# Two-layer transformer with top-k attention, convolution, spatial gating and feed-forward

A Trainium2 kernel in raw Bass, and a series of changes to it. Each change is traced through the code, then its result is given.

The kernel keeps the residual `x` in SBUF and runs `DEPTH` = 2 layers in a hardware loop on each of the five queues. The sync queue streams weight strips into the single buffer `w_raw`; the scalar engine rounds each strip into `w_hi`, GpSimd writes the remainder to `w_lo`, and the tensor engine forms three products per strip in PSUM. The vector engine does norms, rotation, the threshold search for the `TOPK` keys, the attention maxima and the gated additions, while the scalar engine evaluates activations and the feed-forward runs in four groups. Each semaphore is wrapped in a `Signal`, whose `at(l, n)` gives the count after n increments of layer l, shifted by `first` where a start increment is made. Those counts, the `drain` calls on the vector and scalar queues and the program order of each queue order the buffers.

## The inputs

The reference program's inputs, by name, type and shape:

~~~text
x_prompt: float32 [1, 1024, 1024]
x_sample: float32 [1, 32, 1024]
cache_k: float32 [2, 1, 2048, 2, 64]
cache_v: float32 [2, 1, 2048, 2, 64]
cache_kidx: float32 [2, 1, 2048, 64]
state_conv: float32 [2, 1, 30, 256]
c_prompt: float32 [1, 1024]
c_sample: float32 [1, 1024]
w_ada: float32 [2, 1024, 6144]
b_ada: float32 [2, 6144]
g_norm1: float32 [2, 1024]
g_norm2: float32 [2, 1024]
w_in: float32 [2, 1024, 2116]
w_spatial: float32 [2, 4, 128, 128]
b_spatial: float32 [2, 4, 128]
w_dw: float32 [2, 31, 256]
b_dw: float32 [2, 256]
g_cnorm: float32 [2, 256]
w_out: float32 [2, 1024, 1024]
w_gate: float32 [2, 1024, 2816]
w_up: float32 [2, 1024, 2816]
w_down: float32 [2, 2816, 1024]
g_final: float32 [1024]
~~~

## The kernel

This version passes the check below. Parts that the changes do not touch are left out, as marked.

~~~python
from contextlib import ExitStack
import numpy as np
import concourse.bass as bass
from concourse import mybir
ALU = mybir.AluOpType
ACT = mybir.ActivationFunctionType
AX = mybir.AxisListType
F32 = mybir.dt.float32
F32R = mybir.dt.float32r
BF16 = mybir.dt.bfloat16
U32 = mybir.dt.uint32
P = 128
D = 1024
KD = D // P
SEQ, DEC, PAST = 1024, 32, 2048
TOK = SEQ + DEC
NT, TW = 3, TOK // 3
DEPTH = 2
HD = 64
QB = SEQ // P
FF = 22
GROUPS = (6, 5, 6, 5)
TOPK = 256
EPS = 1e-6
CW = 31
HPW = CW - 1 + SEQ + CW - 1 + DEC
CYW = HPW - (CW - 1)
BIG = 1e30
LOWEST = -3e38
SAMPLE_KEYS = PAST + DEC
SEARCHED = list(range(2, QB))
WIDTHS = [(i + 1) * P for i in SEARCHED] + [SAMPLE_KEYS]
SC_AT = [sum(WIDTHS[:n]) for n in range(len(WIDTHS) + 1)]
NSRCH = len(WIDTHS)
BITS = 31
N_DOTS = 4 * sum(-(-w // 512) for w in WIDTHS[:-1])
N_ST = QB * (QB + 1)
N_SST = 2 * (PAST // P + 1)
(S_KIW, S_QI0, S_QI1, S_K, S_V, S_Q0, S_Q1, S_Q2, S_Q3, S_CA0, S_CA1, S_CG0, S_CG1,
 S_AV0, S_AV1, S_AU0, S_AU1) = range(17)
IN_STRIPS = 17
SPILLED = {S_CA0: 0, S_CA1: 1, S_CG0: 2, S_CG1: 3, S_AV0: 4, S_AV1: 5, S_AU0: 6, S_AU1: 7}
OUT_STRIPS = 8
ROTATED = [S_KIW, S_QI0, S_QI1, S_K, S_Q0, S_Q1, S_Q2, S_Q3]
COPIED = [S_V] + sorted(SPILLED)
FIRST_OUT = IN_STRIPS
FIRST_FF = FIRST_OUT + OUT_STRIPS
STRIPS = FIRST_FF + 2 * FF + len(GROUPS) * KD
SEARCH_AFTER = {S_Q1: 2, S_Q2: 2, S_Q3: 3, S_CA0: 3, S_CA1: 3, S_CG0: 3, S_CG1: 3, S_AV0: 3,
                S_AV1: 3, S_AU0: 3, S_AU1: 3}
assert sum(SEARCH_AFTER.values()) == BITS
V_G1, V_G2, V_BADA, V_BDW, V_GCN, V_WDW, V_BS = 0, 8, 16, 64, 66, 68, 130
V_COLS = 386
C_ID, C_ONES, C_MEAN, C_WK, C_GF, C_NSD = 0, P, 2 * P, 3 * P, 3 * P + 2 * NSRCH, 3 * P + 2 * NSRCH + 8
C_COLS = C_NSD + P
TILE = TOK * 4
CYB = -(-CYW * 4 // 32) * 32
class Signal:
    def __init__(self, sem, per_layer, first=0):
        self.sem, self.per_layer, self.first = sem, per_layer, first
    def at(self, l, n):
        return l * self.per_layer + (n + self.first)
def build(nc, a, o):
    a, o = dict(a), dict(o)
    with ExitStack() as ctx:
        def signal(name, per_layer, first=0):
            return Signal(ctx.enter_context(nc.semaphore(name)), per_layer, first)
        base = nc.sbuf_base + (-nc.sbuf_base) % 64
        end = nc.sbuf_usable_end
        def place(name, off, shape, dt):
            size = int(np.prod(shape[1:])) * (2 if dt == BF16 else 4)
            assert base + off + size <= end, (name, base + off + size - end)
            return nc.alloc_sbuf_tensor_at(name, shape, dt, offset=base + off)
        X_O = 0
        H_O = X_O + KD * TILE
        RING_O = H_O + 2 * KD * TILE
        R_O = RING_O + 5 * 4096
        x = place("x", X_O, [P, KD, TOK], F32)
        h_hi = place("h_hi", H_O, [P, KD, TOK], F32R)
        h_lo = place("h_lo", H_O + KD * TILE, [P, KD, TOK], F32R)
        mix = place("mix", H_O, [P, KD, TOK], F32)
        W_O = H_O + KD * TILE
        vaug = place("vaug", W_O, [P, QB + 1, 2, P], F32)
        PT_O = W_O + (QB + 1) * 2 * P * 4
        probs = [place(f"probs{s}", PT_O + s * 2048, [P, 512], F32) for s in range(3)]
        vnat = place("vnat", PT_O, [P, QB + 1, P], F32)
        HP_O = PT_O + 3 * 2048
        hp = place("hp", HP_O, [P, 2, HPW], F32)
        CT_O = HP_O + 2 * HPW * 4
        ctmp = [place(f"ctmp{s}", CT_O + s * CYB, [P, CYW], F32) for s in range(2)]
        wsp = place("wsp", CT_O + CYB, [P, 4, P], F32)
        assert CT_O + 2 * CYB <= RING_O
        w_raw = place("w_raw", RING_O, [P, KD, P], F32)
        w_hi = [place(f"w_hi{s}", RING_O + 4096 * (1 + s), [P, KD, P], F32R) for s in range(2)]
# ... lines 95 to 102 left out
        SC_O = R_O + 9 * TILE
# ... lines 104 to 106 left out
        Z_O = SC_O + SC_AT[-1] * 4
# ... lines 108 to 113 left out
        CS_O = Z_O + 2 * CYB
# ... lines 115 to 131 left out
        def small(name, shape, dt):
            t = place(name, at[0], shape, dt)
            at[0] += int(np.prod(shape[1:])) * (2 if dt == BF16 else 4)
            at[0] += -at[0] % 32
            return t
# ... lines 137 to 163 left out
        ps = ctx.enter_context(nc.psum_tensor("ps", [P, 8, 512], F32))
# ... lines 165 to 167 left out
        def tiles3(bank):
            return ps[:, bank:bank + NT, 0:TW]
        def as3(ap):
            return ap.rearrange("p (a b) -> p a b", a=NT)
        DMA = 16
# ... lines 173 to 175 left out
        cond_ready = signal("cond_ready", 0)
        vec_loaded = signal("vec_loaded", DMA)
        rot_loaded = signal("rot_loaded", DMA)
        wsp_loaded = signal("wsp_loaded", DMA)
        wsp_masked = signal("wsp_masked", 1)
        ada_loaded = [signal(f"ada_loaded{s}", 12 * DMA) for s in range(4)]
        ada_used = signal("ada_used", 48)
        mod_ready = signal("mod_ready", 1)
        sq_ready = signal("sq_ready", 2 * KD)
        sq_taken = signal("sq_taken", 2 * KD)
        sumsq_ready = signal("sumsq_ready", 2)
        rms_summed = signal("rms_summed", 2)
        std_ready = signal("std_ready", 2)
        xn_ready = signal("xn_ready", 2 * KD)
        h_hi_ready = signal("h_hi_ready", 2 * KD)
        h_ready = signal("h_ready", 2 * KD)
        w_loaded = signal("w_loaded", STRIPS * DMA)
        w_hi_ready = signal("w_hi_ready", STRIPS)
        w_ready = signal("w_ready", STRIPS)
        w_used = signal("w_used", STRIPS)
        z_rot = signal("z_rot", len(ROTATED))
        z_act = signal("z_act", len(COPIED))
        spilled = [signal(f"spilled{s}", 4 * DMA) for s in range(2)]
        wi_rows = signal("wi_rows", 1)
        wi_turned = signal("wi_turned", 1)
        wi_ready = signal("wi_ready", 1)
        idx_rot = signal("idx_rot", 3)
        kv_rot = signal("kv_rot", 5)
        ki_twice = signal("ki_twice", DMA)
        ki_stored = signal("ki_stored", DMA)
        kv_stored = signal("kv_stored", 2 * DMA)
        dots_ready = signal("dots_ready", N_DOTS + 5)
        relu_ready = signal("relu_ready", N_DOTS + 5)
        relu_taken = signal("relu_taken", N_DOTS)
        kic_loaded = signal("kic_loaded", 8 * DMA)
        samp_sum = signal("samp_sum", 5)
        samp_taken = signal("samp_taken", 5)
        sel_ready = signal("sel_ready", 1)
# ... lines 214 to 231 left out
        sp_taken = signal("sp_taken", 2)
        v_turned = signal("v_turned", 1)
        v_ones = signal("v_ones", 1)
        v_ready = signal("v_ready", 1)
        s_ready = signal("s_ready", 8 * QB)
        s_taken = signal("s_taken", 8 * QB)
        nm_ready = signal("nm_ready", QB + 1)
        st_ready = signal("st_ready", N_ST + N_SST)
        p_ready = signal("p_ready", N_ST + N_SST)
        pv_used = signal("pv_used", N_ST + N_SST)
        o_taken = signal("o_taken", QB + 1)
        kv_cached = signal("kv_cached", 3 * DMA)
        ss_ready = signal("ss_ready", 10)
        ss_taken = signal("ss_taken", 10)
        c_ready = signal("c_ready", 2)
        m_hi_ready = signal("m_hi_ready", KD)
        m_ready = signal("m_ready", KD)
        x_mixed = signal("x_mixed", KD)
        silu_ready = signal("silu_ready", FF)
        act_ready = signal("act_ready", FF)
        a_hi_ready = signal("a_hi_ready", FF)
        a_ready = signal("a_ready", FF)
        x_fed = signal("x_fed", len(GROUPS) * KD, 1)
        carried = signal("carried", 0)
        y_stored = [signal(f"y_stored{s}", 0) for s in range(2)]
        block = ctx.enter_context(nc.Block())
        G_STRIP = [FIRST_FF + 2 * sum(GROUPS[:g]) + g * KD for g in range(len(GROUPS))]
        G_BLOCK = [sum(GROUPS[:g]) for g in range(len(GROUPS))]
        DOTS = [(n, i, c, min(512, (i + 1) * P - c), h) for n, i in enumerate(SEARCHED)
                for c in range(0, (i + 1) * P, 512) for h in range(4)]
        assert len(DOTS) == N_DOTS
        samp_chunks = [(c, min(512, SAMPLE_KEYS - c)) for c in range(0, SAMPLE_KEYS, 512)]
        def settle(eng):
            eng.sem_inc(carried.sem, 1)
        def strip_bank(j):
            return 3 * (j % 2) if j < FIRST_OUT else 3 * ((j - FIRST_OUT) % 2)
        @block.sync
        def _(sp):
# ... lines 270 to 272 left out
            with sp.Fori(0, DEPTH) as l:
                def load_strip(j, src, nk=KD):
                    sp.wait_ge(w_ready.sem, w_ready.at(l, j))
                    settle(sp)
                    sp.dma_start(w_raw[:, 0:nk, :], src).then_inc(w_loaded.sem, 16)
                sp.wait_ge(x_fed.sem, x_fed.at(l, 0))
                settle(sp)
                sp.dma_start(vec[:], a["vec"][l]).then_inc(vec_loaded.sem, 16)
                sp.dma_start(cossin[:], a["cossin"]).then_inc(rot_loaded.sem, 16)
                for m in range(48):
                    if m >= 4:
                        sp.wait_ge(ada_used.sem, ada_used.at(l, m - 3))
                        settle(sp)
                    sp.dma_start(w_ada[m % 4][:], a["w_ada"][l, m]).then_inc(ada_loaded[m % 4].sem, 16)
                for j in range(IN_STRIPS):
                    load_strip(j, a["w_in"][l, j])
                    if j == S_K:
                        sp.wait_ge(idx_rot.sem, idx_rot.at(l, 1))
                        sp.dma_start(ki[64:128, :], ki[0:64, :]).then_inc(ki_twice.sem, 16)
                        settle(sp)
                        sp.dma_start(o["ki"][l], ki[0:64, :]).then_inc(ki_stored.sem, 16)
                    if j == S_Q2:
                        sp.wait_ge(kv_rot.sem, kv_rot.at(l, 1))
                        settle(sp)
                        sp.dma_start(o["k"][l], k[:]).then_inc(kv_stored.sem, 16)
                        for c in range(4):
                            if c >= 1:
                                sp.wait_ge(samp_taken.sem, samp_taken.at(l, c))
                                settle(sp)
                            for e in range(2):
                                sp.dma_start(kic[64 * e:64 * e + 64, :], a["kidx"][l, :, 512 * c:512 * c + 512])\
                                    .then_inc(kic_loaded.sem, 16)
                    if j - 2 in SPILLED:
                        sp.wait_ge(z_act.sem, z_act.at(l, 1 + COPIED.index(j - 2)))
                        sp.dma_start(a["spill"][SPILLED[j - 2]], stage[j % 2][:]).then_inc(spilled[j % 2].sem, 16)
                load_strip(FIRST_OUT, a["w_out"][l, 0])
                for j in (S_AU0, S_AU1):
                    sp.wait_ge(z_act.sem, z_act.at(l, 1 + COPIED.index(j)))
                    sp.dma_start(a["spill"][SPILLED[j]], stage[j % 2][:]).then_inc(spilled[j % 2].sem, 16)
                settle(sp)
                sp.dma_start(o["v"][l], vT[:]).then_inc(kv_stored.sem, 16)
                sp.wait_ge(w_used.sem, w_used.at(l, IN_STRIPS))
                settle(sp)
                sp.dma_start(wsp[:], a["wsp"][l]).then_inc(wsp_loaded.sem, 16)
                for s in range(2):
                    sp.wait_ge(spilled[s].sem, spilled[s].at(l, 4 * 16))
                    settle(sp)
                sp.wait_ge(kv_rot.sem, kv_rot.at(l, 5))
                sp.dma_start(gv[:], a["spill"][4:6].rearrange("m p t -> p m t")).then_inc(gv_loaded.sem, 16)
                sp.dma_start(mix[:, 2:4, :], a["spill"][6:8].rearrange("m p t -> p m t")).then_inc(gu_loaded.sem, 16)
                for m in range(2):
                    sp.dma_start(hp[:, m, CW - 1:CW - 1 + SEQ], a["spill"][m, :, 0:SEQ]).then_inc(conv_loaded.sem, 16)
                    sp.dma_start(hp[:, m, HPW - DEC:HPW], a["spill"][m, :, SEQ:TOK]).then_inc(conv_loaded.sem, 16)
                    sp.dma_start(hp[:, m, CW - 1 + SEQ:HPW - DEC], a["state"][l, :, m]).then_inc(conv_loaded.sem, 16)
                sp.dma_start(mix[:, 6:8, :], a["spill"][2:4].rearrange("m p t -> p m t")).then_inc(conv_loaded.sem, 16)
                sp.wait_ge(st_done.sem, st_done.at(l, 2))
                settle(sp)
                sp.dma_start(o["av"][l], gv[:, :, SEQ:TOK]).then_inc(av_stored.sem, 16)
                sp.wait_ge(hp_ready.sem, hp_ready.at(l, 1))
                settle(sp)
                sp.dma_start(o["cp"][l], hp[:, :, SEQ:SEQ + CW - 1]).then_inc(conv_stored.sem, 16)
                sp.dma_start(o["cs"][l], hp[:, :, HPW - CW + 1:HPW]).then_inc(conv_stored.sem, 16)
                sp.wait_ge(sel_ready.sem, sel_ready.at(l, 1))
                settle(sp)
                sp.dma_start(kcache[:], a["kcache"][l]).then_inc(kv_cached.sem, 16)
                sp.wait_ge(v_ones.sem, v_ones.at(l, 1))
                settle(sp)
                for n in range(2):
                    sp.dma_start(vcache[:, :, n, 0:HD], a["vcache"][l, :, :, n]).then_inc(kv_cached.sem, 16)
# ... lines 342 to 357 left out
        def _(pool):
            with pool.Fori(0, DEPTH) as l:
                def split_lo(j, slot):
                    pool.wait_ge(w_hi_ready.sem, w_hi_ready.at(l, j + 1))
                    nc.gpsimd.tensor_tensor(w_lo[slot][:], w_raw[:], w_hi[slot][:].bitcast(F32), ALU.subtract)\
                        .then_inc(w_ready.sem, 1)
                for j in range(IN_STRIPS):
                    split_lo(j, j % 2)
                split_lo(FIRST_OUT, 0)
                pool.wait_ge(w_used.sem, w_used.at(l, IN_STRIPS))
                pool.wait_ge(wsp_loaded.sem, wsp_loaded.at(l, 16))
                settle(pool)
                nc.gpsimd.affine_select(out=wsp[:], in_=wsp[:], compare_op=ALU.is_ge, fill=0.0, base=0,
                                        pattern=[[0, 4], [1, P]], channel_multiplier=-1).then_inc(wsp_masked.sem, 1)
                nc.gpsimd.memset(hp[:, :, 0:CW - 1], 0.0)
                nc.gpsimd.memset(vaug[:, :, :, HD:P], 1.0)
                pool.wait_ge(sel_ready.sem, sel_ready.at(l, 1))
                settle(pool)
                nc.gpsimd.memset(vcache[:, :, :, HD:P], 1.0).then_inc(v_ones.sem, 1)
                pool.wait_ge(gate_sig.sem, gate_sig.at(l, 1))
# ... lines 378 to 393 left out
        def _(act):
# ... lines 395 to 422 left out
            def split_hi(l, j, slot, after_ada=False):
                act.wait_ge(w_loaded.sem, w_loaded.at(l, (j + 1) * 16))
                if after_ada:
                    act.wait_ge(ada_used.sem, ada_used.at(l, 48))
                elif isinstance(j, int) and j == FIRST_OUT:
                    act.wait_ge(w_used.sem, w_used.at(l, j))
                else:
                    act.wait_ge(w_used.sem, w_used.at(l, j - 1))
                nc.scalar.copy(w_hi[slot][:], w_raw[:]).then_inc(w_hi_ready.sem, 1)
            act.wait_ge(const_loaded.sem, 32)
# ... lines 433 to 435 left out
            with act.Fori(0, DEPTH) as l:
                act.wait_ge(x_fed.sem, x_fed.at(l, 0))
                norm(l, 0)
                split_hi(l, 1, 1)
                n_dots = 0
                def relu_step(n, bank, w, src_w=None):
                    act.wait_ge(dots_ready.sem, dots_ready.at(l, n + 1))
                    if 2 <= n < N_DOTS + 2:
                        act.wait_ge(relu_taken.sem, relu_taken.at(l, min(n - 1, N_DOTS)))
                    nc.scalar.activation(relu[n % 2][:, 0:w], ps[:, bank, 0:w], ACT.Relu).then_inc(relu_ready.sem, 1)
                for j in range(IN_STRIPS):
                    bank = strip_bank(j)
                    if j == S_KIW:
                        act.wait_ge(w_used.sem, w_used.at(l, j + 1))
                        nc.scalar.copy(as3(wiT[64:68, :]), ps[64:68, bank:bank + NT, 0:TW]).then_inc(wi_rows.sem, 1)
                    if j in COPIED:
                        act.wait_ge(w_used.sem, w_used.at(l, j + 1))
                        if j == S_V:
                            dst, func = vT, ACT.Copy
# ... lines 455 to 475 left out
                def standardize(s, src, tmp, bank, width):
                    act.wait_ge(st_cent.sem, st_cent.at(l, s + 1))
                    nc.scalar.activation(tmp, src, ACT.Square).then_inc(st_sq.sem, 1)
                    act.wait_ge(st_var.sem, st_var.at(l, s + 1))
                    nc.scalar.activation(tmp.rearrange("p (a b) -> p a b", a=NT), ps[:, bank:bank + NT, 0:width // NT],
                                         ACT.Sqrt, bias=eps[:, 0:1]).then_inc(st_std.sem, 1)
# ... lines 482 to 497 left out
                def tap():
                    m, t = taps.pop(0)
                    wt = vec[:, V_WDW + CW * m + t:V_WDW + CW * m + t + 1]
                    if t == 0:
                        nc.scalar.activation(cy[:, m, :], hp[:, m, 0:CYW], ACT.Identity,
                                             bias=vec[:, V_BDW + m:V_BDW + m + 1], scale=wt).then_inc(tap_ready.sem, 1)
                        return
                    n = (CW - 1) * m + t
                    if n > 2:
                        act.wait_ge(tap_added.sem, tap_added.at(l, n - 2))
                    nc.scalar.mul(ctmp[t % 2][:], hp[:, m, t:t + CYW], wt).then_inc(tap_ready.sem, 1)
# ... lines 509 to 544 left out
                for g, nf in enumerate(GROUPS):
                    with act.Fori(0, nf) as f:
                        j = f * 2 + G_STRIP[g]
                        act.wait_ge(w_used.sem, w_used.at(l, j + 1))
                        act.wait_ge(act_ready.sem, act_ready.at(l, f + G_BLOCK[g]))
                        nc.scalar.activation(as3(silu[:]), tiles3(0), ACT.Silu).then_inc(silu_ready.sem, 1)
                        split_hi(l, j + 2, 0)
                        act.wait_ge(act_ready.sem, act_ready.at(l, f + (G_BLOCK[g] + 1)))
                        act.wait_ge(x_fed.sem, x_fed.at(l, KD * g))
                        nc.scalar.copy(a_hi[:, f, :], act_f[:]).then_inc(a_hi_ready.sem, 1)
                        split_hi(l, j + 3, 1)
                    last_group = g == len(GROUPS) - 1
                    with act.Fori(0, KD // 2 - (1 if last_group else 0)) as d:
                        for e in range(2):
                            split_hi(l, d * 2 + (G_STRIP[g] + 2 * nf + 2 + e), e)
            act.wait_ge(x_fed.sem, x_fed.at(DEPTH, 0))
            norm(DEPTH, 0, final=True)
        @block.tensor
        def _(pe):
            def rms(l, which):
                pe.wait_ge(sumsq_ready.sem, sumsq_ready.at(l, which + 1))
                for t in range(NT):
                    last = nc.tensor.matmul(ps[:, 3 + t, 0:TW], ones, sumsq[:, t * TW:(t + 1) * TW],
                                            start=True, stop=True)
                last.then_inc(rms_summed.sem, 1)
            def strip(l, j, slot, bank, nk, hi, lo, k_ready=None):
                pe.wait_ge(w_ready.sem, w_ready.at(l, j + 1))
                for kk in range(nk):
                    if k_ready is not None:
                        pe.wait_ge(k_ready[0].sem, k_ready[0].at(l, k_ready[1] + kk + 1))
                    for p, (wt, mv) in enumerate(((w_hi, hi), (w_hi, lo), (w_lo, hi))):
                        for t in range(NT):
                            last = nc.tensor.matmul(ps[:, bank + t, 0:TW], wt[slot][:, kk, :],
                                                    mv[:, kk, t * TW:(t + 1) * TW],
                                                    start=(kk == 0 and p == 0), stop=(kk == nk - 1 and p == 2))
                last.then_inc(w_used.sem, 1)
            pe.wait_ge(const_loaded.sem, 32)
            pe.wait_ge(cond_ready.sem, 1)
            pe.wait_ge(consts_made.sem, 1)
            with pe.Fori(0, DEPTH) as l:
# ... lines 585 to 637 left out
                def standardize(s, src, tmp, bank, width):
                    w = width // NT
                    for t in range(NT):
                        last = nc.tensor.matmul(ps[:, bank + t, 0:w], mean_w, src[:, t * w:(t + 1) * w], start=True, stop=True)
                    last.then_inc(st_mean.sem, 1)
                def variance(s, src, tmp, bank, width):
                    w = width // NT
                    pe.wait_ge(st_sq.sem, st_sq.at(l, s + 1))
                    for t in range(NT):
                        last = nc.tensor.matmul(ps[:, bank + t, 0:w], mean_w, tmp[:, t * w:(t + 1) * w], start=True, stop=True)
                    last.then_inc(st_var.sem, 1)
# ... lines 649 to 676 left out
                pe.wait_ge(sp_taken.sem, sp_taken.at(l, 2))
                def masked(i, kb):
                    return i in SEARCHED or kb == i
                def selection(i, c0, w):
                    if i in SEARCHED:
                        s0 = SC_AT[SEARCHED.index(i)]
                        return notsel[:, s0 + c0:s0 + c0 + w]
                    assert c0 == i * P
                    return notsel_diag[:]
                def logits(i):
                    if i == SEARCHED[0]:
                        pe.wait_ge(sel_ready.sem, sel_ready.at(l, 1))
                    for n in range(2):
                        for b in range(4):
# ... lines 691 to 701 left out
                                last = nc.tensor.matmul(ps[:, bank + c // 512, m0 - c:w], neg_ident[:, 0, :],
                                                        selection(i, m0, c + w - m0), start=False, stop=True)
                            last.then_inc(s_ready.sem, 1)
                steps = [(i, kb, n) for i in range(QB) for kb in range(i + 1) for n in range(2)]
                def st(t):
                    i, kb, n = steps[t]
                    if kb == 0 and n == 0:
                        pe.wait_ge(nm_ready.sem, nm_ready.at(l, i + 1))
                    if t >= 2:
                        pe.wait_ge(p_ready.sem, p_ready.at(l, t - 1))
                    dst = ps[:, t % 2, :]
                    nc.tensor.matmul(dst, k[64 * n:64 * n + 64, kb * P:(kb + 1) * P],
                                     q[64 * n:64 * n + 64, :, i * P:(i + 1) * P], start=True, stop=False)
                    if masked(i, kb):
                        nc.tensor.matmul(dst, selection(i, kb * P, P), neg_ident[:], start=False, stop=False)
                    nc.tensor.matmul(dst, ones_r[:], negmax[n][:], start=False, stop=True).then_inc(st_ready.sem, 1)
                def pv(t):
                    i, kb, n = steps[t]
                    if kb == 0 and n == 0:
                        pe.wait_ge(o_taken.sem, o_taken.at(l, i))
                    pe.wait_ge(p_ready.sem, p_ready.at(l, t + 1))
                    nc.tensor.matmul(ps[:, 2 + n, :], vaug[:, kb, n, :], probs[t % 3][:], start=(kb == 0),
                                     stop=(kb == i)).then_inc(pv_used.sem, 1)
                logits(0)
                t = 0
                for i in range(QB):
                    if i + 1 < QB:
                        logits(i + 1)
                    for _ in range(2 * (i + 1)):
                        st(t)
                        if t > i * (i + 1):
                            pv(t - 1)
                        t += 1
                    pv(t - 1)
                for n in range(2):
                    qs = q_samp[64 * n:64 * n + 64, :]
                    for c, (c0, w) in enumerate(samp_chunks):
# ... lines 739 to 749 left out
                def sst(t):
                    n, kb = divmod(t, N_SST // 2)
                    rows = P if kb < PAST // P else DEC
                    if t == 0:
                        pe.wait_ge(nm_ready.sem, nm_ready.at(l, QB + 1))
                    pe.wait_ge(p_ready.sem, p_ready.at(l, N_ST + t - 1))
                    dst = ps[0:rows, (N_ST + t) % 2, 0:P]
                    settle(pe)
                    keys = (kcache[64 * n:64 * n + 64, kb * P:(kb + 1) * P] if kb < PAST // P
                            else k[64 * n:64 * n + 64, SEQ:TOK])
                    nc.tensor.matmul(dst, keys, q[64 * n:64 * n + 64, :, SEQ:TOK], start=True, stop=False)
                    s0 = SC_AT[NSRCH - 1] + kb * P
                    nc.tensor.matmul(dst, notsel[0:DEC, s0:s0 + rows], neg_fold[:], start=False, stop=False)
                    nc.tensor.matmul(dst, ones[:, 0:rows], negmax[n][:, 0, :].bitcast(F32), start=False, stop=True)\
                        .then_inc(st_ready.sem, 1)
                def spv(t):
                    n, kb = divmod(t, N_SST // 2)
                    rows = P if kb < PAST // P else DEC
                    if t == 0:
                        pe.wait_ge(o_taken.sem, o_taken.at(l, QB))
                    pe.wait_ge(p_ready.sem, p_ready.at(l, N_ST + t + 1))
                    vals = vcache[:, kb, n, :] if kb < PAST // P else vaug[0:DEC, QB, n, :]
                    nc.tensor.matmul(ps[:, 2 + n, 0:P], vals, probs[(N_ST + t) % 3][0:rows, 0:P], start=(kb == 0),
                                     stop=(kb == PAST // P)).then_inc(pv_used.sem, 1)
                for t in range(N_SST):
                    sst(t)
# ... lines 776 to 793 left out
                for g, nf in enumerate(GROUPS):
                    with pe.Fori(0, nf) as f:
                        for e, taken in enumerate((silu_ready, act_ready)):
                            pe.wait_ge(x_fed.sem, x_fed.at(l, KD * g))
                            pe.wait_ge(taken.sem, taken.at(l, f + G_BLOCK[g]))
                            strip(l, f * 2 + (G_STRIP[g] + e), e, 3 * e, KD, h_hi, h_lo,
                                  (h_ready, KD) if (g, e) == (0, 0) else None)
                    with pe.Fori(0, KD // 2) as d:
                        for e in range(2):
                            pe.wait_ge(x_fed.sem, x_fed.at(l, d * 2 + (KD * g + e - 1)))
                            strip(l, d * 2 + (G_STRIP[g] + 2 * nf + e), e, 3 * e, nf, a_hi, a_lo,
                                  (a_ready, G_BLOCK[g]) if e == 0 else None)
            rms(DEPTH, 0)
        @block.vector
        def _(dve):
            def norm(l, which, final=False):
                c0 = KD * which
                for kk in range(KD):
# ... lines 812 to 816 left out
                    dve.drain()
                dve.sem_inc(sumsq_ready.sem, 1)
                if which == 0 and not final:
                    modulation(l)
                dve.wait_ge(std_ready.sem, std_ready.at(l, which + 1))
                nc.vector.reciprocal(rstd[:], rstd[:])
                dve.drain()
                for kk in range(KD + 1):
                    if kk < KD:
                        if kk >= 2:
                            dve.wait_ge(h_hi_ready.sem, h_hi_ready.at(l, c0 + kk - 1))
                        nc.vector.tensor_tensor(xn[kk % 2][:], x[:, kk, :], rstd[:], ALU.mult).then_inc(xn_ready.sem, 1)
                    if kk >= 1 and not final:
                        dve.wait_ge(h_hi_ready.sem, h_hi_ready.at(l, c0 + kk))
                        nc.vector.tensor_tensor(h_lo[:, kk - 1, :], hf[(kk - 1) % 2][:], h_hi[:, kk - 1, :].bitcast(F32),
                                                ALU.subtract).then_inc(h_ready.sem, 1)
            def modulation(l):
                dve.wait_ge(vec_loaded.sem, vec_loaded.at(l, 16))
                dve.wait_ge(ada_used.sem, ada_used.at(l, 48))
                made = ps[:, 7, 0:96].rearrange("p (s k c) -> p s k c", s=6, c=2)
                b_ada = vec[:, V_BADA:V_BADA + 48].rearrange("p (s k) -> p s k", s=6)
                for c in range(2):
                    nc.vector.tensor_tensor(mod[:, :, :, c], made[:, :, :, c], b_ada, ALU.add)
                dve.drain()
                for which, g0 in enumerate((V_G1, V_G2)):
                    for c in range(2):
                        last = nc.vector.scalar_tensor_tensor(out=gain[:, which, :, c], in0=mod[:, 3 * which + 1, :, c],
                                                              scalar=1.0, in1=vec[:, g0:g0 + KD], op0=ALU.add, op1=ALU.mult)
                last.then_inc(mod_ready.sem, 1)
            dve.wait_ge(const_loaded.sem, 32)
            dve.sem_inc(x_fed.sem, 1)
            nc.vector.memset(eps[:], EPS)
            nc.vector.memset(score[:], 0.0)
            nc.vector.memset(s_cnt[:], 0.0)
            nc.vector.memset(w_raw[:], 0.0)
            nc.vector.tensor_copy(ones_r[:], ones)
            for b in range(4):
                nc.vector.tensor_scalar(neg_ident[:, b, :], ident, -BIG, None, ALU.mult)
                nc.vector.tensor_scalar(neg_fold[:, b, :], ident[0:DEC, 0:DEC], -BIG, None, ALU.mult)
                nc.vector.tensor_copy(fold[DEC * b:DEC * (b + 1), :], ident[DEC * b:DEC * (b + 1), DEC * b:DEC * (b + 1)])
            nc.vector.tensor_copy(notsel_diag[:], con[:, C_NSD:C_NSD + P])
            dve.drain()
            dve.sem_inc(consts_made.sem, 1)
            dve.wait_ge(x_loaded.sem, 16)
            cos, sin = cossin[:, 0, :], cossin[:, 1, :]
            swap_pairs = [i ^ 1 for i in range(32)]
            with dve.Fori(0, DEPTH) as l:
                norm(l, 0)
                def rotate(bank, rows, dst, done):
                    z = ps[0:rows, bank:bank + NT, 0:TW]
                    nc.vector.tensor_tensor(as3(dst), z, as3(cos[0:rows, :]), ALU.mult)
                    nc.vector.stream_shuffle(as3(swapped[0:rows, :]), z, swap_pairs).then_inc(z_rot.sem, 1)
                    dve.drain()
                    nc.vector.tensor_tensor(swapped[0:rows, :], swapped[0:rows, :], sin[0:rows, :], ALU.mult)
                    dve.drain()
                    nc.vector.tensor_tensor(dst, dst, swapped[0:rows, :], ALU.add).then_inc(done.sem, 1)
                def count_ge(out_col, n, scalar):
                    rows = P if n < NSRCH - 1 else DEC
                    nc.vector.tensor_scalar(notsel[0:rows, SC_AT[n]:SC_AT[n + 1]], score[0:rows, SC_AT[n]:SC_AT[n + 1]],
                                            scalar, None, ALU.is_ge, ALU.add, accum_out=out_col[0:rows, n:n + 1])
# ... lines 877 to 890 left out
                def turn():
                    for n in range(NSRCH):
                        rows = P if n < NSRCH - 1 else DEC
                        sc = score[0:rows, SC_AT[n]:SC_AT[n + 1]]
                        nc.vector.tensor_scalar(sc, sc, s_sgn[0:rows, n:n + 1], None, ALU.mult)
# ... lines 896 to 935 left out
                for j in range(IN_STRIPS):
                    bank = strip_bank(j)
                    if j in ROTATED:
                        dve.drain()
                        dve.wait_ge(w_used.sem, w_used.at(l, j + 1))
                    if j == S_KIW:
                        rotate(bank, 64, ki[0:64, :], idx_rot)
# ... lines 943 to 990 left out
                def centre(s, src, bank, width):
                    dve.wait_ge(st_mean.sem, st_mean.at(l, s + 1))
                    v = src.rearrange("p (a b) -> p a b", a=NT)
                    nc.vector.tensor_tensor(v, v, ps[:, bank:bank + NT, 0:width // NT], ALU.subtract).then_inc(st_cent.sem, 1)
                def scale(s, src, tmp):
                    dve.wait_ge(st_std.sem, st_std.at(l, s + 1))
                    nc.vector.reciprocal(tmp, tmp)
                    dve.drain()
                    nc.vector.tensor_tensor(src, src, tmp, ALU.mult).then_inc(st_done.sem, 1)
# ... lines 1000 to 1018 left out
                def maxima(i):
                    smax = smax2[:, i % 2, :]
                    for h in range(8):
                        s = 8 * i + h
                        dve.wait_ge(s_ready.sem, s_ready.at(l, s + 1))
                        bank = 4 + 2 * (s % 2)
                        width = (i + 1) * P
                        src = ps[:, bank:bank + 2, :].rearrange("p a b -> p (a b)")[:, 0:width]
                        nc.vector.tensor_reduce(smax[:, h:h + 1], src, AX.X, ALU.max).then_inc(s_taken.sem, 1)
                    dve.drain()
                def diagonals(i):
                    smax = smax2[:, i % 2, :]
                    if i >= 1:
                        dve.wait_ge(st_ready.sem, st_ready.at(l, i * (i + 1)))
                    else:
                        dve.wait_ge(vn_turned.sem, vn_turned.at(l, 2))
                        dve.wait_ge(av_stored.sem, av_stored.at(l, 16))
                    for n in range(2):
                        for b in range(4):
                            last = nc.vector.tensor_scalar(negmax[n][:, b, :], ident, smax[:, 4 * n + b:4 * n + b + 1], -1.0,
                                                           ALU.mult, ALU.mult)
                    last.then_inc(nm_ready.sem, 1)
                def output(i, t_end, w, c0, c1):
                    dve.wait_ge(pv_used.sem, pv_used.at(l, t_end))
                    for n in range(2):
                        nc.vector.reciprocal(recip[:, 0:4 * w], ps[64:128, 2 + n, 0:4 * w])
                        dve.drain()
                        last = nc.vector.tensor_tensor(mix[64 * n:64 * n + 64, 2:6, c0:c1],
                                                       ps[0:64, 2 + n, 0:4 * w].rearrange("p (b t) -> p b t", b=4),
                                                       recip[:, 0:4 * w].rearrange("p (b t) -> p b t", b=4), ALU.mult)
                        dve.drain()
                    dve.sem_inc(o_taken.sem, 1)
                maxima(0)
                diagonals(0)
# ... lines 1053 to 1080 left out
                def add_gated(which, d, bank, done):
                    for c, dst, src in (
                            (0, x[:, d, 0:2 * TW].rearrange("p (a b) -> p a b", a=2), ps[:, bank:bank + 2, 0:TW]),
                            (0, x[:, d, 2 * TW:SEQ], ps[:, bank + 2, 0:SEQ - 2 * TW]),
                            (1, x[:, d, SEQ:TOK], ps[:, bank + 2, SEQ - 2 * TW:TW])):
                        last = nc.vector.scalar_tensor_tensor(out=dst, in0=src, scalar=mod[:, which, d, c:c + 1],
                                                              in1=dst, op0=ALU.mult, op1=ALU.add)
                    last.then_inc(done.sem, 1)
                with dve.Fori(0, KD // 2) as d:
                    for e in range(2):
                        dve.wait_ge(w_used.sem, w_used.at(l, d * 2 + (FIRST_OUT + e + 1)))
                        add_gated(2, d * 2 + e, 3 * e, x_mixed)
                norm(l, 1)
                for g, nf in enumerate(GROUPS):
                    with dve.Fori(0, nf) as f:
                        dve.wait_ge(w_used.sem, w_used.at(l, f * 2 + (G_STRIP[g] + 2)))
                        dve.wait_ge(silu_ready.sem, silu_ready.at(l, f + (G_BLOCK[g] + 1)))
                        nc.vector.tensor_tensor(as3(act_f[:]), as3(silu[:]), tiles3(3), ALU.mult).then_inc(act_ready.sem, 1)
                        dve.wait_ge(a_hi_ready.sem, a_hi_ready.at(l, f + (G_BLOCK[g] + 1)))
                        nc.vector.tensor_tensor(a_lo[:, f, :], act_f[:], a_hi[:, f, :].bitcast(F32), ALU.subtract)\
                            .then_inc(a_ready.sem, 1)
                        dve.drain()
                    with dve.Fori(0, KD // 2) as d:
                        for e in range(2):
                            dve.wait_ge(w_used.sem, w_used.at(l, d * 2 + (G_STRIP[g] + 2 * nf + e + 1)))
                            add_gated(5, d * 2 + e, 3 * e, x_fed)
            norm(DEPTH, 0, final=True)
def _tokens(prompt, sample):
    both = np.concatenate([np.asarray(prompt)[0], np.asarray(sample)[0]], 0)
    return np.ascontiguousarray(both.T.reshape(-1, P, TOK).transpose(1, 0, 2))
def _rotary():
    half = HD // 2
    inv = np.power(np.float64(10000.0), (np.float32(-2.0) * np.arange(half, dtype=np.float32) / np.float32(HD))
                   .astype(np.float64)).astype(np.float32)
    pos = np.concatenate([np.arange(SEQ), PAST + np.arange(DEC)]).astype(np.float32)
    ang = (pos[None, :] * inv[:, None]).astype(np.float32).astype(np.float64)
    row = np.arange(P) % HD
    cos, sin = np.cos(ang)[row // 2], np.sin(ang)[row // 2]
    return np.stack([cos, np.where(row % 2 == 0, -1.0, 1.0)[:, None] * sin], 1).astype(np.float32)
def kernel(**inputs):
    import concourse.bacc as bacc
    from concourse.bass_utils import run_bass_kernel_spmd
    A = {n: np.asarray(v, np.float32) if np.asarray(v).dtype == np.float32 else np.asarray(v) for n, v in inputs.items()}
    pair = (np.arange(HD) % 2) * (HD // 2) + np.arange(HD) // 2
    def heads(*hs):
        return np.concatenate([h * HD + pair for h in hs])
# ... lines 1127 to 1135 left out
    rows = np.concatenate([np.arange(256)] + [256 + h * HD + np.arange(HD) for b in range(4) for h in (b, 4 + b)]
                          + [768 + np.arange(256)])
    def strips(w, kb):
        return w.reshape(DEPTH, kb, P, -1, P).transpose(0, 3, 2, 1, 4)
    def by_part(v):
        return v.reshape(DEPTH, -1, P).transpose(0, 2, 1)
    bs = A["b_spatial"].reshape(DEPTH, 2, 2, 1, P)
    bs = np.broadcast_to(bs, (DEPTH, 2, 2, HD, P)).reshape(DEPTH, 2, P, P).transpose(0, 2, 1, 3).reshape(DEPTH, P, 2 * P)
    vec = np.concatenate([
        by_part(A["g_norm1"]), by_part(A["g_norm2"]), by_part(A["b_ada"]), by_part(A["b_dw"]), by_part(A["g_cnorm"]),
        A["w_dw"].transpose(0, 2, 1).reshape(DEPTH, 2, P, CW).transpose(0, 2, 1, 3).reshape(DEPTH, P, 2 * CW),
        bs], 2)
    assert vec.shape[2] == V_COLS
    consts = np.zeros((P, C_COLS), np.float32)
    consts[:, C_ID:C_ID + P] = np.eye(P)
# ... lines 1151 to 1178 left out
    a = {n[3:]: nc.dram_tensor(n, v.shape, F32, kind="ExternalInput").ap() for n, v in arrays.items()}
    a["spill"] = nc.dram_tensor("spill", (8, P, TOK), F32, kind="Internal").ap()
    o = {n: nc.dram_tensor(f"out_{n}", s, F32, kind="ExternalOutput").ap() for n, s in shapes.items()}
# ... lines 1182 to 1195 left out
~~~

## The check

Each version is built for the chip and then run in the instruction-level simulator with its race detector on. The run must end, and the outputs must be finite and agree with the reference within bounds. A version can fail by a data race (a PSUM bank conflict among them), a semaphore race, a deadlock, NaN or inf, wrong values, a read of memory that it has not written, or a refusal by the build. The simulator fills memory that was never written with NaN and refuses most reads of bytes that still belong to an earlier tile.

## Change 1, to the kernel above

~~~diff
--- before.py
+++ after.py
@@ -191,8 +191,8 @@
         h_ready = signal("h_ready", 2 * KD)
         w_loaded = signal("w_loaded", STRIPS * DMA)
         w_hi_ready = signal("w_hi_ready", STRIPS)
-        w_ready = signal("w_ready", STRIPS)
-        w_used = signal("w_used", STRIPS)
+        w_ready = signal("w_ready", STRIPS, 1)
+        w_used = signal("w_used", STRIPS, 1)
         z_rot = signal("z_rot", len(ROTATED))
         z_act = signal("z_act", len(COPIED))
         spilled = [signal(f"spilled{s}", 4 * DMA) for s in range(2)]
@@ -247,8 +247,8 @@
         m_hi_ready = signal("m_hi_ready", KD)
         m_ready = signal("m_ready", KD)
         x_mixed = signal("x_mixed", KD)
-        silu_ready = signal("silu_ready", FF)
-        act_ready = signal("act_ready", FF)
+        silu_ready = signal("silu_ready", FF, 1)
+        act_ready = signal("act_ready", FF, 1)
         a_hi_ready = signal("a_hi_ready", FF)
         a_ready = signal("a_ready", FF)
         x_fed = signal("x_fed", len(GROUPS) * KD, 1)
@@ -717,7 +717,7 @@
                     nc.tensor.matmul(dst, ones_r[:], negmax[n][:], start=False, stop=True).then_inc(st_ready.sem, 1)
                 def pv(t):
                     i, kb, n = steps[t]
-                    if kb == 0 and n == 0:
+                    if kb == 0 and n == 0 and i >= 1:
                         pe.wait_ge(o_taken.sem, o_taken.at(l, i))
                     pe.wait_ge(p_ready.sem, p_ready.at(l, t + 1))
                     nc.tensor.matmul(ps[:, 2 + n, :], vaug[:, kb, n, :], probs[t % 3][:], start=(kb == 0),
@@ -844,7 +844,8 @@
                                                               scalar=1.0, in1=vec[:, g0:g0 + KD], op0=ALU.add, op1=ALU.mult)
                 last.then_inc(mod_ready.sem, 1)
             dve.wait_ge(const_loaded.sem, 32)
-            dve.sem_inc(x_fed.sem, 1)
+            for passed in (x_fed, w_ready, w_used, silu_ready, act_ready):
+                dve.sem_inc(passed.sem, 1)
             nc.vector.memset(eps[:], EPS)
             nc.vector.memset(score[:], 0.0)
             nc.vector.memset(s_cnt[:], 0.0)
~~~

This change declares `w_ready`, `w_used`, `silu_ready` and `act_ready` with `first=1`, has the vector block add one to each at the start, and skips `pv`'s `o_taken` wait when `i` is 0. Two things are to be checked: whether each added increment lands before any other engine's increment of that semaphore, and whether each layer's first `pv` writes to `ps` banks 2 and 3 follow the preceding layer's `output` reads.

The loop over `passed` runs on the vector queue ahead of `dve.sem_inc(consts_made.sem, 1)`. The tensor block waits for `consts_made` before its layer loop, so every `last.then_inc(w_used.sem, 1)` comes later. `split_lo` raises `w_ready` only after `w_hi_ready`, which follows `w_loaded`, which follows `load_strip(0)` waiting for `w_ready.at(0, 0)`, now 1; only the vector block can supply that one. The scalar block raises `silu_ready` behind a wait for `w_used.at(l, j + 1)`, 27 or more, and `act_ready` is raised by the vector block itself. Each start increment is therefore first, and `at(l, n)` still means n finished events.

`output` reads banks 2 and 3 and drains before it raises `o_taken`. In layer 0 the skipped wait asked for 0. In layer 1 it asked for layer 0's outputs, but the tensor block has by then passed `x_fed.at(l, KD * g)` with l = 0 and g = 3, which is 25. The 24 `add_gated` increments in it stand behind those drains on the vector queue, so the first `pv` writes follow the reads.

Verdict: it passes the check.

Result: the version passed the check.

## Change 2, to the kernel above

~~~diff
--- before.py
+++ after.py
@@ -844,7 +844,8 @@
                                                               scalar=1.0, in1=vec[:, g0:g0 + KD], op0=ALU.add, op1=ALU.mult)
                 last.then_inc(mod_ready.sem, 1)
             dve.wait_ge(const_loaded.sem, 32)
-            dve.sem_inc(x_fed.sem, 1)
+            for passed in (x_fed, w_ready, w_used, silu_ready, act_ready):
+                dve.sem_inc(passed.sem, 1)
             nc.vector.memset(eps[:], EPS)
             nc.vector.memset(score[:], 0.0)
             nc.vector.memset(s_cnt[:], 0.0)
~~~

This change has the vector block add one to `w_ready`, `w_used`, `silu_ready` and `act_ready` at the start, beside `x_fed`, and leaves the `Signal` declarations as printed. Two things are to be checked: whether `strip`'s wait on `w_ready` implies that `split_lo` has finished that strip's `w_lo[slot]`, and whether the waits on `w_used` before reads of `ps` imply that the strip's last matmul has finished.

`w_ready` keeps `first` 0, so `w_ready.at(0, n)` is n, while the vector block raises the count to 1 at the start. `strip` for strip 0 waits for `w_ready.at(0, 1)`, which is 1, and that is met before `split_lo` has run. It says nothing about `w_lo[0]`.

`w_used` is shifted alike: before `rotate` for `S_KIW` the vector block waits for 1, with no matmul of strip 0 behind it. Both faults stand behind the norm, since `modulation` waits for 48 of `ada_used` and `h_lo`, strip 0's operand, is written after that.

The sync queue breaks earlier. Straight after issuing the 48th `w_ada` load, `load_strip(0)` waits for 0 and issues its DMA into `w_raw`. `load_strip(1)` waits for `w_ready.at(0, 1)`, already met, and issues a second DMA into the same bytes. No wait on `w_loaded` lies between, and the Trainium skill ("DMA: Bandwidth & Descriptors") states that two DMAs on one queue are not ordered. The two writes of `w_raw` race.

Verdict: it fails with a data race.

Result: the version failed with a data race.

~~~text
RaceCondition: Single-core race (core 0)
WRITE(w_raw_62) without proper synchronization with prior op WRITE(w_raw_62) that updates w_loaded to 16, but this WRITE only waited on w_loaded >= 0. Both are SDMA packets (numbered per (queue, engine) ring, over the whole run, in the order their producers registered them): prior is packets on HWDGE queue of SP (qSPDynamicHW) engines 0,1,2,3,4,5,6,7,8,9,10,11,12,13,14,15 (#53 on engine 0); current is packets on HWDGE queue of SP (qSPDynamicHW) engines 0,1,2,3,4,5,6,7,8,9,10,11,12,13,14,15 (#54 on engine 0): same ring (engine 0), but no packet from #53 up to (not including) #54 carries DMB or  [cut]
[cut]
~~~

## Change 3, to the kernel above

~~~diff
--- before.py
+++ after.py
@@ -1099,7 +1099,6 @@
                         dve.wait_ge(a_hi_ready.sem, a_hi_ready.at(l, f + (G_BLOCK[g] + 1)))
                         nc.vector.tensor_tensor(a_lo[:, f, :], act_f[:], a_hi[:, f, :].bitcast(F32), ALU.subtract)\
                             .then_inc(a_ready.sem, 1)
-                        dve.drain()
                     with dve.Fori(0, KD // 2) as d:
                         for e in range(2):
                             dve.wait_ge(w_used.sem, w_used.at(l, d * 2 + (G_STRIP[g] + 2 * nf + e + 1)))
~~~

This change removes the `dve.drain()` that ends each iteration of the vector block's feed-forward loop, after the subtraction into `a_lo`. Two things are to be checked: whether the next iteration's write of `act_f` is ordered after the subtraction's read of `act_f`, and whether `a_ready` alone orders the writes of `a_lo` before the matmuls in `strip` that read them.

In trip f the vector block writes `act_f`, waits for `a_hi_ready`, and subtracts into `a_lo`, reading `act_f` and raising `a_ready`. In trip f + 1 it waits for `w_used` and `silu_ready` and writes `act_f`. `silu_ready` follows `act_ready`, raised by the product, and the strips counted in `w_used` wait for `w_ready`, `x_fed`, `silu_ready`, `act_ready` and, in group 0, `h_ready`. None of these comes after the subtraction. The only printed wait on `a_ready` is in the down-projection, after all trips of the group. So the new write is tied by waits to the old product and not to the subtraction's read; without the drain only the vector queue's program order stands between the two, which is not a wait, and they race on `act_f` between trips 0 and 1.

For `a_lo`, the e = 0 strips wait for `a_ready.at(l, G_BLOCK[g] + kk + 1)` before each kk, and the e = 1 strips follow them on the tensor queue. The Trainium skill ("PSUM — Partial Sum Buffer") says an increment attached to an engine instruction fires on its completion, so that place holds without a drain.

On a chip the subtraction, about 1.3 µs, ends long before strip j + 3's 72 matmuls release the next product. The ordering rule is still broken at `act_f`.

Verdict: it fails with a data race.

Result: the version failed with a data race.

~~~text
RaceCondition: Single-core race (core 0)
WRITE(act_f_107) without proper synchronization with prior op READ(act_f_107) which is DVE instruction #811, but this WRITE is only synchronized with DVE instructions through #810.
Prior Instruction I-10494 : DVE TensorTensor out=[dt.float32r@a_lo_105_set:R[DVE_tmp_10501][[6336, 128], [1, 1056]]] in=[dt.float32@act_f_107_set:[[1056, 128], [1, 1056]], dt.float32@a_hi_104_set:R[DVE_tmp_10499][[6336, 128], [1, 1056]]] op=AluOpType.subtract  update:S[a_ready]++1
Current Instruction I-10492 : DVE TensorTensor wait:S[silu_ready]>=R[DVE_tmp_10489] out=[dt.float32@act_f_107_set:[[1056, 128], [1, 1056]]] in=[dt.float32@silu_106_set:[[1056, 128], [1, 1056]], dt.float32@ps_set+1536:[[4096, 128], [512, 3], [1, 352]]] op=AluOpType.mult  update:S[act_ready]++1
~~~
